# Rescheduling of the gathered-row (sparse) work inside the expert-V phase: gain load, row pacing, partial-sum adds and the ACT-queue loads that feed them

A Trainium2 kernel in raw Bass, reviewed for correctness before it was run.

## The reference

~~~python
import jax, jax.numpy as jnp
from jax import lax
import numpy as np
D_MODEL = 2048
BATCH = 1
SEQ = 256
DEPTH = 1
MEM_LEN = 256
EPS = 1e-6
GN_EPS = 1e-5
ROPE_THETA = 10000.0
HEAD_DIM = 64
ATT_Q_HEADS = 16
ATT_KV_HEADS = 2
ATT_WIDTH = ATT_Q_HEADS * HEAD_DIM
WINDOW = 128
BLOCK = 128
RET_HEADS = 4
RET_HEAD_DIM = 256
RET_WIDTH = RET_HEADS * RET_HEAD_DIM
RET_CHUNK = 128
MIX_WIDTH = ATT_WIDTH + RET_WIDTH
ATT_KV_WIDTH = ATT_KV_HEADS * HEAD_DIM
IN_COLS = ATT_WIDTH + 2 * ATT_KV_WIDTH + 4 * RET_WIDTH
XATT_HEADS = 4
XATT_HEAD_DIM = 128
XATT_WIDTH = XATT_HEADS * XATT_HEAD_DIM
PEER_HEADS = 8
PEER_N_KEYS = 128
PEER_N_EXPERTS = PEER_N_KEYS * PEER_N_KEYS
PEER_QUERY_DIM = 256
PEER_HALF_DIM = PEER_QUERY_DIM // 2
PEER_TOPK = 16
PEER_TOKEN_BLOCK = 128
kernel_name = "hymba_swa_retnet_peer_hybrid"
def rmsnorm(x, g):
    xf = x.astype(jnp.float32)
    y = xf * lax.rsqrt(jnp.mean(xf * xf, axis=-1, keepdims=True) + EPS)
    return (y * g.astype(jnp.float32)).astype(x.dtype)
def rope(x, positions):
    dh = x.shape[-1]
    inv_freq = ROPE_THETA ** (-jnp.arange(0, dh, 2, dtype=jnp.float32) / dh)
    ang = positions.astype(jnp.float32)[..., None] * inv_freq
    cos = jnp.cos(ang)[:, :, None, :]
    sin = jnp.sin(ang)[:, :, None, :]
    xf = x.astype(jnp.float32)
    x1, x2 = xf[..., : dh // 2], xf[..., dh // 2:]
    out = jnp.concatenate([x1 * cos - x2 * sin, x2 * cos + x1 * sin], axis=-1)
    return out.astype(x.dtype)
def sliding_window_attention(q, k, v, sinks):
    B, S = q.shape[0], q.shape[1]
    nb = S // BLOCK
    G = ATT_Q_HEADS // ATT_KV_HEADS
    qb = q.reshape(B, nb, BLOCK, ATT_KV_HEADS, G, HEAD_DIM)
    kb = k.reshape(B, nb, BLOCK, ATT_KV_HEADS, HEAD_DIM)
    vb = v.reshape(B, nb, BLOCK, ATT_KV_HEADS, HEAD_DIM)
    pad = ((0, 0), (1, 0), (0, 0), (0, 0), (0, 0))
    kk = jnp.concatenate([jnp.pad(kb, pad)[:, :-1], kb], axis=2)
    vv = jnp.concatenate([jnp.pad(vb, pad)[:, :-1], vb], axis=2)
    scores = jnp.einsum('bnqhgd,bnkhd->bnhgqk', qb, kk).astype(jnp.float32) * (HEAD_DIM ** -0.5)
    qi = jnp.arange(BLOCK)[:, None] + BLOCK
    ki = jnp.arange(2 * BLOCK)[None, :]
    band = (qi - ki >= 0) & (qi - ki < WINDOW)
    blk = jnp.arange(nb)[:, None, None]
    valid = band[None] & ((blk > 0) | (ki[None] >= BLOCK))
    scores = jnp.where(valid[None, :, None, None], scores, -jnp.inf)
    sink = sinks.astype(jnp.float32).reshape(ATT_KV_HEADS, G)[None, None, :, :, None, None]
    sink = jnp.broadcast_to(sink, scores.shape[:-1] + (1,))
    probs = jax.nn.softmax(jnp.concatenate([scores, sink], axis=-1), axis=-1)[..., :-1]
    out = jnp.einsum('bnhgqk,bnkhd->bnqhgd', probs.astype(v.dtype), vv)
    return out.reshape(B, S, ATT_Q_HEADS, HEAD_DIM)
def retention(q, k, v):
    B, S = q.shape[0], q.shape[1]
    C = RET_CHUNK
    nc = S // C
    qc = q.astype(jnp.float32).reshape(B, nc, C, RET_HEADS, RET_HEAD_DIM)
    kc = k.astype(jnp.float32).reshape(B, nc, C, RET_HEADS, RET_HEAD_DIM) * (RET_HEAD_DIM ** -0.5)
    vc = v.astype(jnp.float32).reshape(B, nc, C, RET_HEADS, RET_HEAD_DIM)
    log_gamma = jnp.log1p(-jnp.exp2(-5.0 - jnp.arange(RET_HEADS, dtype=jnp.float32)))
    idx = jnp.arange(C, dtype=jnp.float32)
    diff = idx[:, None] - idx[None, :]
    decay = jnp.where(diff[None] >= 0, jnp.exp(jnp.maximum(diff, 0.0)[None] * log_gamma[:, None, None]), 0.0)
    inner = jnp.einsum('bnihd,bnjhd->bnhij', qc, kc) * decay[None, None]
    inner_out = jnp.einsum('bnhij,bnjhe->bnihe', inner, vc)
    zeta = jnp.exp((C - 1 - idx)[None, :] * log_gamma[:, None])
    xi = jnp.exp((idx + 1)[None, :] * log_gamma[:, None])
    kv = jnp.einsum('bnjhd,hj,bnjhe->bnhde', kc, zeta, vc)
    chunk_decay = jnp.exp(C * log_gamma)[None, :, None, None]
    def step(state, kv_n):
        return state * chunk_decay + kv_n, state
    init = jnp.zeros((B, RET_HEADS, RET_HEAD_DIM, RET_HEAD_DIM), jnp.float32)
    _, states = lax.scan(step, init, jnp.moveaxis(kv, 1, 0))
    states = jnp.moveaxis(states, 0, 1)
    cross = jnp.einsum('bnihd,hi,bnhde->bnihe', qc, xi, states)
    return (inner_out + cross).reshape(B, S, RET_HEADS, RET_HEAD_DIM)
def hybrid_mixer(xn, positions, w_in, sinks, att_gain, ret_gain, w_out):
    B, S, _ = xn.shape
    dt = xn.dtype
    h = xn @ w_in
    splits = [ATT_WIDTH, ATT_WIDTH + ATT_KV_WIDTH, ATT_WIDTH + 2 * ATT_KV_WIDTH]
    base = ATT_WIDTH + 2 * ATT_KV_WIDTH
    splits += [base + RET_WIDTH, base + 2 * RET_WIDTH, base + 3 * RET_WIDTH]
    qa, ka, va, qr, kr, vr, gr = jnp.split(h, splits, axis=-1)
    qa = rope(qa.reshape(B, S, ATT_Q_HEADS, HEAD_DIM), positions)
    ka = rope(ka.reshape(B, S, ATT_KV_HEADS, HEAD_DIM), positions)
    va = va.reshape(B, S, ATT_KV_HEADS, HEAD_DIM)
    oa = sliding_window_attention(qa, ka, va, sinks).astype(jnp.float32)
    oa = oa * lax.rsqrt(jnp.mean(oa * oa, axis=-1, keepdims=True) + EPS)
    oa = oa.reshape(B, S, ATT_WIDTH) * att_gain.astype(jnp.float32)
    qr = rope(qr.reshape(B, S, RET_HEADS, RET_HEAD_DIM), positions)
    kr = rope(kr.reshape(B, S, RET_HEADS, RET_HEAD_DIM), positions)
    vr = vr.reshape(B, S, RET_HEADS, RET_HEAD_DIM)
    orr = retention(qr, kr, vr)
    mu = jnp.mean(orr, axis=-1, keepdims=True)
    var = jnp.mean(jnp.square(orr - mu), axis=-1, keepdims=True)
    orr = ((orr - mu) * lax.rsqrt(var + GN_EPS)).reshape(B, S, RET_WIDTH) * ret_gain.astype(jnp.float32)
    orr = orr * jax.nn.silu(gr.astype(jnp.float32))
    y = jnp.concatenate([oa, orr], axis=-1).astype(dt)
    return y @ w_out
def memory_cross_attention(xn, memn, w_xq, w_xk, w_xv, w_xo):
    B, S, _ = xn.shape
    M = memn.shape[1]
    q = (xn @ w_xq).reshape(B, S, XATT_HEADS, XATT_HEAD_DIM)
    k = (memn @ w_xk).reshape(B, M, XATT_HEADS, XATT_HEAD_DIM)
    v = (memn @ w_xv).reshape(B, M, XATT_HEADS, XATT_HEAD_DIM)
    s = jnp.einsum('bshd,bmhd->bhsm', q, k).astype(jnp.float32) * (XATT_HEAD_DIM ** -0.5)
    p = jax.nn.softmax(s, axis=-1).astype(v.dtype)
    o = jnp.einsum('bhsm,bmhd->bshd', p, v).reshape(B, S, XATT_WIDTH)
    return o @ w_xo
def peer_ffn(xn, w_pq, sub_keys, expert_u, expert_v):
    B, S, D = xn.shape
    T = B * S
    xt = xn.reshape(T, D)
    q = (xt @ w_pq).reshape(T, PEER_HEADS, 2, PEER_HALF_DIM)
    s = jnp.einsum('thpd,hpkd->thpk', q, sub_keys).astype(jnp.float32)
    s1, i1 = lax.top_k(s[:, :, 0], PEER_TOPK)
    s2, i2 = lax.top_k(s[:, :, 1], PEER_TOPK)
    cand_s = (s1[..., :, None] + s2[..., None, :]).reshape(T, PEER_HEADS, PEER_TOPK * PEER_TOPK)
    cand_i = (i1[..., :, None] * PEER_N_KEYS + i2[..., None, :]).reshape(T, PEER_HEADS, PEER_TOPK * PEER_TOPK)
    top_s, top_pos = lax.top_k(cand_s, PEER_TOPK)
    experts = jnp.take_along_axis(cand_i, top_pos, axis=-1)
    gates = jax.nn.softmax(top_s, axis=-1).astype(xn.dtype)
    nblk = T // PEER_TOKEN_BLOCK
    hk = PEER_HEADS * PEER_TOPK
    def block(args):
        xb, eb, gb = args
        u = jnp.take(expert_u, eb, axis=0)
        act = jax.nn.gelu(jnp.einsum('tkd,td->tk', u, xb), approximate=False)
        v = jnp.take(expert_v, eb, axis=0)
        return jnp.einsum('tk,tkd->td', gb * act, v)
    y = lax.map(block, (xt.reshape(nblk, PEER_TOKEN_BLOCK, D),
                        experts.reshape(nblk, PEER_TOKEN_BLOCK, hk),
                        gates.reshape(nblk, PEER_TOKEN_BLOCK, hk)))
    return y.reshape(B, S, D)
def setup_inputs(seed: int = 0) -> dict:
    key = jax.random.key(seed)
    ks = jax.random.split(key, 24)
    nrm = jax.random.normal
    f32 = jnp.float32
    def gain(k, n):
        return 1.0 + 0.02 * nrm(k, (DEPTH, n), f32)
    x = nrm(ks[0], (BATCH, SEQ, D_MODEL), f32)
    mem = nrm(ks[1], (BATCH, MEM_LEN, D_MODEL), f32)
    offsets = jax.random.randint(ks[2], (BATCH, 1), 0, 4096, dtype=jnp.int32)
    positions = offsets + jnp.arange(SEQ, dtype=jnp.int32)[None, :]
    return {
        "x": x,
        "mem": mem,
        "positions": positions,
        "mix_norm_gain": gain(ks[3], D_MODEL),
        "w_in": nrm(ks[4], (DEPTH, D_MODEL, IN_COLS), f32) * D_MODEL ** -0.5,
        "att_sinks": nrm(ks[5], (DEPTH, ATT_Q_HEADS), f32),
        "att_out_gain": gain(ks[6], ATT_WIDTH),
        "ret_out_gain": gain(ks[7], RET_WIDTH),
        "w_out": nrm(ks[8], (DEPTH, MIX_WIDTH, D_MODEL), f32) * MIX_WIDTH ** -0.5,
        "cross_norm_gain": gain(ks[9], D_MODEL),
        "mem_norm_gain": gain(ks[10], D_MODEL),
        "w_xq": nrm(ks[11], (DEPTH, D_MODEL, XATT_WIDTH), f32) * D_MODEL ** -0.5,
        "w_xk": nrm(ks[12], (DEPTH, D_MODEL, XATT_WIDTH), f32) * D_MODEL ** -0.5,
        "w_xv": nrm(ks[13], (DEPTH, D_MODEL, XATT_WIDTH), f32) * D_MODEL ** -0.5,
        "w_xo": nrm(ks[14], (DEPTH, XATT_WIDTH, D_MODEL), f32) * XATT_WIDTH ** -0.5,
        "ffn_norm_gain": gain(ks[15], D_MODEL),
        "w_peer_q": nrm(ks[16], (DEPTH, D_MODEL, PEER_HEADS * PEER_QUERY_DIM), f32) * D_MODEL ** -0.5,
        "peer_sub_keys": nrm(ks[17], (DEPTH, PEER_HEADS, 2, PEER_N_KEYS, PEER_HALF_DIM), f32) * PEER_HALF_DIM ** -0.5,
        "peer_u": nrm(ks[18], (DEPTH, PEER_N_EXPERTS, D_MODEL), f32) * D_MODEL ** -0.5,
        "peer_v": nrm(ks[19], (DEPTH, PEER_N_EXPERTS, D_MODEL), f32) * (PEER_HEADS * PEER_TOPK) ** -0.5,
        "final_norm_gain": 1.0 + 0.02 * nrm(ks[20], (D_MODEL,), f32),
    }
def reference(x, mem, positions, mix_norm_gain, w_in, att_sinks, att_out_gain, ret_out_gain, w_out,
              cross_norm_gain, mem_norm_gain, w_xq, w_xk, w_xv, w_xo, ffn_norm_gain,
              w_peer_q, peer_sub_keys, peer_u, peer_v, final_norm_gain):
    for l in range(DEPTH):
        x = x + hybrid_mixer(rmsnorm(x, mix_norm_gain[l]), positions, w_in[l], att_sinks[l],
                             att_out_gain[l], ret_out_gain[l], w_out[l])
        x = x + memory_cross_attention(rmsnorm(x, cross_norm_gain[l]), rmsnorm(mem, mem_norm_gain[l]),
                                       w_xq[l], w_xk[l], w_xv[l], w_xo[l])
        x = x + peer_ffn(rmsnorm(x, ffn_norm_gain[l]), w_peer_q[l], peer_sub_keys[l], peer_u[l], peer_v[l])
    return rmsnorm(x, final_norm_gain)
_drawn_inputs = setup_inputs
def setup_inputs(seed=0):
    import zlib
    import numpy as np
    out = dict(_drawn_inputs(seed))
    spreads = {}
    factors = {'att_sinks': 8.0,
     'att_out_gain': 4.74,
     'ret_out_gain': 8.0,
     'cross_norm_gain': 8.0,
     'mem_norm_gain': 8.0,
     'ffn_norm_gain': 52.975,
     'final_norm_gain': 8.286}
    for name, (base, spread) in spreads.items():
        noise = np.random.default_rng([zlib.crc32(name.encode()), seed]).standard_normal(out[name].shape)
        drawn = base * np.exp(spread * noise) if base else spread * noise
        out[name] = __import__('jax').numpy.asarray(drawn.astype(out[name].dtype))
    for name, factor in factors.items():
        out[name] = (out[name] * factor).astype(out[name].dtype)
    return out
~~~

## The kernel before

This version passed the check below.

Parts that the change does not touch are left out, as marked.

~~~python
from contextlib import ExitStack
import concourse.bass as bass
from concourse import mybir
F32 = mybir.dt.float32
F32R = mybir.dt.float32r
BF16 = mybir.dt.bfloat16
I32 = mybir.dt.int32
U32 = mybir.dt.uint32
ALU = mybir.AluOpType
ACT = mybir.ActivationFunctionType
AX = mybir.AxisListType.X
P = 128
T = 256
TB = T // P
D = 2048
DC = D // P
EPS = 1e-6
GN_EPS = 1e-5
HD, QH, KVH = 64, 16, 2
RH, RD = 4, 256
XH, XD = 4, 128
PH, NK, TOPK = 8, 128, 16
HP = 2 * PH
QA, KA, VA = 0, 1024, 1152
QR, KR, VR, GR = 1280, 2304, 3328, 4352
IN_COLS = 5376
PW = 1024
RAW, FIRST_LOADS = 6, 4
SPL = 3
BODY = 12
X_CHUNKS = [slice(0, 2), slice(2, 4), slice(4, 8), slice(8, 12), slice(12, 16)]
IN_TILES = [(0, 512), (512, 512), (1024, 256)] + [(QR + 512 * n, 512) for n in range(8)]
W_IN = 0
W_XK = W_IN + DC * IN_COLS // PW
W_OUT = W_XK + 8
W_XQ = W_OUT + 32
W_XV = W_XQ + 8
W_XO = W_XV + 8
W_PQ = W_XO + 8
FRONT = W_PQ + 32
U0 = FRONT
V0 = U0 + 2 * NK
END = V0 + 2 * NK
assert FRONT % BODY == 0
N_IN = 9
N_XK = N_IN + 1
N_OUT = N_XK + 4
N_XQ = N_OUT + 1
N_XV = N_XQ + 1
N_XO = N_XV + 4
N_PQ = N_XO + 4
A_X, A_MEM, A_Y, A_X1, A_MEM2, A_O, A_X2, A_NORMED = 0, 8, 16, 24, 32, 40, 44, 52
T_Y, T_X1, T_X2 = 0, 8, 16
CHUNKS_PER_BODY = BODY // 2
C_TABLES, C_GATE = 48, 54
C_ONES = C_GATE - 2
GROUPS = 3
TS = P // GROUPS
TD = T - TS
PER = -(-P // GROUPS)
TOK_PAIRS = TD // 2
RING = 3
ACT_BANKS = 3
FOLD_BODY = 10
OPENING, SPARE_BLOCKS, VECTOR_LOW = 8, 5, 8
LAST_BODY = 2 * NK // BODY - 1
RESIDUAL = (FOLD_BODY * BODY + 2, LAST_BODY * BODY + 6)
ROWS_FROM, WEIGHTS_AT_PIECE, ROWS_UNTIL = 15, 127, 234
ADDED_AT = (*range(240, 239 + GROUPS), 251)
def taken(n):
    if n < PER:
        return ROWS_FROM + n * (WEIGHTS_AT_PIECE - 6 - ROWS_FROM) // PER
    return WEIGHTS_AT_PIECE + 1 + (n - PER) * (ROWS_UNTIL - WEIGHTS_AT_PIECE) // PER
def issued(n):
    return 3 + n if n < RING else taken(n - RING) + 2
PAIRS_PER_BODY = 10
assert CHUNKS_PER_BODY % ACT_BANKS == 0 and V0 % 2 == 0 and U0 % BODY == 0
U_BODIES = 2 * NK // BODY
REST = 2 * NK - U_BODIES * BODY
BIG = NK * T
H_AT = 0
XT_AT = 4096
ANG_AT = 8192
Y_AT = TB * IN_COLS
GN_AT = Y_AT + TB * D
QAT_AT = GN_AT + D
KT_AT = QAT_AT + 8 * T
P_AT = KT_AT + 2 * T
PT_AT = P_AT + 1088
KX_AT = P_AT + 2048
VX_AT = KX_AT + 1024
CS_AT = VX_AT + 1024
DEC_AT = CS_AT + 2 * TB * 160
MASK_AT = DEC_AT + 512
ZETA_AT = MASK_AT + 256
INV_AT = ZETA_AT + 8
XI_AT, QXI_AT = VX_AT, VX_AT + 512
QRT_AT = INV_AT + 160
KRT_AT = QRT_AT + RH * 512
IT_AT = KRT_AT + 2 * 512
ST_AT = IT_AT + RH * 256
KZ_AT = ST_AT + 2 * 512
SMALL_AT = KZ_AT + 2 * 256
IDENT_AT = BIG - P
IOTA_AT = IDENT_AT - P
GAIN_AT = IOTA_AT - 6 * DC
ONES_AT = SMALL_AT + 64
DIAG_AT = ONES_AT + P
RB_AT = DIAG_AT + T
BN_AT = RB_AT + T
assert BN_AT + 64 <= GAIN_AT
MEMT_AT = QAT_AT
MEM_AT = QRT_AT
assert MEMT_AT + DC * T <= KX_AT
X1_AT, QXT_AT, TMP_AT = 0, 8192, 4096
ZH_AT = Y_AT + 48
ZL_AT = ZH_AT + DC * T
XR_AT = QRT_AT
PX_AT, PXT_AT = 4096, 6144
HEAD_BANK = (0, 1, 2, 7)
NORM_STEPS = 4
QPT_AT = 19456
C_FREE = QPT_AT // TD
SK_AT = QPT_AT + HP * T
S_AT = SK_AT + HP * P
assert ZL_AT + DC * T <= QPT_AT and ZH_AT >= QXT_AT + XH * T and TMP_AT + DC * T <= ZH_AT
TK_AT = S_AT + TB * HP * P
SEL_AT = NK * TD
PICK_AT = SEL_AT + GROUPS * P
IDX_AT = PICK_AT + 3 * PER + 1
SUMS_AT = IDX_AT + PER
XG_AT = -(-(SUMS_AT + 2 * PER) // 64) * 64
LATE_AT = XG_AT + D
assert SK_AT <= SEL_AT and SUMS_AT + 2 * PER <= TK_AT and LATE_AT + ACT_BANKS * TD <= GAIN_AT
SS, VAR, ROOT, R = 0, 10, 20, 30
N_X, N_MEM, N_X1, N_X2, N_LAST = 0, 2, 4, 6, 8
A_SS, A_VAR, A_ROOT, A_R = 40, 72, 104, 136
R_VAR, R_ROOT, R_R = 168, 176, 184
MX, RV, UNREAD = 192, 216, 232
CM, NM, SM, CR, SC = 40, 48, 56, 64, 72
LAST_SS = 76
SPARSE_R, ONE = 233, 234
TOP = 80
# ... lines 144 to 146 left out
PI = 3.14159250
def hymba_layer(nc, x, mem, x_t, mem_t, pos, gain_cols, gain_rows, w_front, w_u, w_v, sub_keys, sinks,
                ident_d, iota_d, mask_d, decay_d, zeta_d, xi_d, inv_d, u_rows, v_rows, sparse_d, x2_dram, x2t_dram, out, out_rows):
    ctx = ExitStack()
    with ctx:
        def sb(name, shape, dt=F32):
            return ctx.enter_context(nc.sbuf_tensor(name, shape, dt))
        def sem(name):
            return ctx.enter_context(nc.semaphore(name))
        in_big = ExitStack()
        in_big.enter_context(nc.sbuf_tensor("below_z", [P, ZH_AT], F32))
        zh = in_big.enter_context(nc.sbuf_tensor("zh", [P, DC, T], F32R))
        zl = in_big.enter_context(nc.sbuf_tensor("zl", [P, DC, T], F32R))
# ... lines 160 to 167 left out
        i2_table = of_u.enter_context(nc.sbuf_tensor("i2_table", [P, T], F32))
        hot2_rows = of_u.enter_context(nc.sbuf_tensor("hot2_rows", [P, 2, 2, 2, P], F32R))
        of_u.enter_context(nc.sbuf_tensor("hot_skew", [P, 16], F32))
        hot1_row = of_u.enter_context(nc.sbuf_tensor("hot1_row", [P, 2, P], F32R))
# ... lines 172 to 175 left out
        x_parts = first.enter_context(nc.sbuf_tensor("x_parts", [P, 2, DC, T], F32R))
# ... lines 177 to 180 left out
        ps = ctx.enter_context(nc.psum_tensor("ps", [P, 8, 512], F32))
# ... lines 182 to 184 left out
        def at(off, *dims):
# ... lines 186 to 193 left out
            if len(dims) == 4:
                v = v.rearrange("p (a b c d) -> p a b c d", a=dims[0], b=dims[1], c=dims[2])
            return v
        ident = at(IDENT_AT, P)
        IOTA_F32 = at(IOTA_AT, P)
        H = at(H_AT, TB, IN_COLS)
        Y = at(Y_AT, TB, D)
        QAT = at(QAT_AT, 8, T)
        KT = at(KT_AT, KVH, T)
        PR = at(P_AT, 1088)
        PT = at(PT_AT, 8, P)
        KX = at(KX_AT, XH, T)
        VX = at(VX_AT, TB, XH * XD)
        CS = at(CS_AT, 2, TB, 160)
        DEC = at(DEC_AT, RH, P)
        MASK = at(MASK_AT, 2, P)
        ZETA = at(ZETA_AT, RH)
        XI = at(XI_AT, RH, P)
        QXI = at(QXI_AT, 2, 2, P)
        INV = at(INV_AT, 160)
        QRT = at(QRT_AT, RH, 2, T)
        KRT = at(KRT_AT, 2, 2, T)
        IT = at(IT_AT, RH, TB, P)
        ST = at(ST_AT, 2, 2, RD)
        KZ = at(KZ_AT, 2, RD)
        SINK = at(SMALL_AT, QH)
        POSI = at(SMALL_AT + 16, TB).bitcast(I32)
        POSF = at(SMALL_AT + 18, TB)
        NEG_SINK = at(SMALL_AT + 24, QH)
        ANG = at(ANG_AT, 3, TB * 160)
        TURN = at(ANG_AT + 1280, 2, TB * 160).bitcast(I32)
        XT = at(XT_AT, DC, T)
        XT_SQ, X_SUM = at(Y_AT, DC, T), at(QAT_AT, T)
        MEMT = at(MEMT_AT, DC, T)
        GAIN = at(GAIN_AT, 6, DC)
        ONES = at(ONES_AT, P)
        DIAG = at(DIAG_AT, TB, P)
        RB = at(RB_AT, T)
        BN = at(BN_AT, TB * RH, 6)
        MV = at(BN_AT + 48, TB * RH, 2)
        TMP = at(TMP_AT, DC, T)
        X1 = at(X1_AT, TB, D)
        XR = at(XR_AT, TB, D)
        QXT = at(QXT_AT, XH, T)
        WARM = at(QRT_AT, 512)
        PX = at(PX_AT, XH * TB, T)
        PXT = at(PXT_AT, XH, TB, T)
        QPT = at(QPT_AT, HP, T)
        SK = at(SK_AT, HP, NK)
        S = at(S_AT, TB * PH, 2 * NK)
        W = at(0, NK, TD)
        SEL = at(SEL_AT, GROUPS, P)
        PICK = at(PICK_AT, 3 * PER + 1)
        PICK_GATE, PICK_R = at(PICK_AT + 2 * PER, PER), at(PICK_AT + 3 * PER, 1)
        IDX, SUMS, WEIGHTS = (at(IDX_AT + k * PER, PER) for k in range(3))
        X_GAINED = at(XG_AT, D)
        X_S = x2_back[:, 0]
        ROW = [x2_back[:, 1], gather_low[:, 0], gather_low[:, 1]]
        X2_BACK = [x2_back[:, h, 0:8 * TD].rearrange("p (a b) -> p a b", a=8) for h in range(2)]
        FIRST = X2_BACK[0]
        LATE = at(LATE_AT, ACT_BANKS, TD)
        SUM_SQ, ONE_SQ = (at(LATE_AT + k * TD, TD) for k in range(2))
        Y_S, ADDEND = X_GAINED[0:TS], [ROW[1 + k % 2][0:TS] for k in range(GROUPS + 1)]
        SQ, OUT = at(0, DC, TD), at(DC * TD, DC, TD)
        SECOND = at(2 * DC * TD, 8, TD)
        LAST_VAR, LAST_ROOT, LAST_R = (at(10240 + k * TD, TD) for k in range(3))
        LAST_T, LAST_R_PS = ps[:, 1, 0:TD], ps[:, 2, 0:TD]
        LAST_ONES = at(12288, P)
# ... lines 262 to 272 left out
        sparse_in, x_s_in, gain_s_in, last_gain_s_in = sem("sparse_in"), sem("x_s_in"), sem("gain_s_in"), sem("last_gain_s_in")
        group_in, group_added = [sem(f"group_in{i}") for i in range(GROUPS)], sem("group_added")
        row_in = [sem(f"row_in{i}") for i in range(RING)]
        picks, rows_taken, residual_due, residual_in = sem("picks"), sem("rows_taken"), sem("residual_due"), sem("residual_in")
        sparse_gelu, sparse_out = sem("sparse_gelu"), sem("sparse_out")
        ones_ready, sq_act, last_sums = sem("ones_ready"), sem("sq_act"), sem("last_sums")
# ... lines 279 to 311 left out
        def act_source(first_count, m):
            if first_count == A_X:
                return XT[:, m, :]
            if first_count in (A_MEM, A_MEM2):
                return MEMT[:, m, :]
            return ps[:, pair_bank(first_count, m // 2), m % 2 * T:(m % 2 + 1) * T]
        gain_of = {A_X: 0, A_MEM: 1, A_MEM2: 1, A_Y: 2, A_X1: 3, A_X2: 4}
        freed_by = {A_MEM: W_XK - 8, A_Y: W_XK, A_X1: W_XQ - 8, A_MEM2: W_XQ, A_NORMED: W_PQ - 1}
        def low_of_u(i, j):
            return lo_done, i * BODY + (U0 + j + 1)
        def low_of_v(i, j):
            if isinstance(i, int) and i == 0 and j < OPENING:
                return lo_done, V0 + j + 1
            return lo_v_done, i * BODY + (j - OPENING + 1)
        block = ctx.enter_context(nc.Block())
        @block.sync
# ... lines 328 to 380 left out
        def _(pool):
# ... lines 382 to 412 left out
            def gather(n):
                if n < RING:
                    pool.wait_ge(used, V0)
                else:
                    pool.wait_ge(rows_taken, n - RING + 1)
                nc.gpsimd.indirect_dma_start(ROW[n % RING], None, u_rows if n < PER else v_rows,
                                             bass.IndirectOffsetOnAxis(IDX[:, n % PER:n % PER + 1].bitcast(I32), 0)
                                             ).then_inc(row_in[n % RING], 16)
            asked = 0
            for j in range(2 * NK):
                if j < OPENING:
                    rest_of_v(j)
                if j == 3:
                    pool.wait_ge(picks, 1)
                while asked < 2 * PER and j >= issued(asked):
                    gather(asked)
                    asked += 1
            assert asked == 2 * PER
            pool.wait_ge(glo_done, 2 * NK)
            for c in range(8):
# ... lines 433 to 441 left out
        def _(act):
# ... lines 443 to 590 left out
                for what, k in ACT_POINTS.get(U0 + j, ()):
                    do[what](k)
                if j == 4:
                    act.wait_ge(x2_out, 16)
                if j % 2 == 1 and j >= 5:
                    gelu(0, j // 2 - 2)
            def body(i):
                for j in range(BODY):
                    high(j, i, U0)
                    if j % 2 == 1:
                        gelu(i * CHUNKS_PER_BODY - ACT_BANKS, j // 2 - 2 + ACT_BANKS)
            with act.Fori(1, C_TABLES // CHUNKS_PER_BODY - 1) as i:
                body(i)
            act.wait_ge(top_ready, 1)
            act.dma_start(SEL, sparse_d.rearrange("p (a b) -> p a b", a=GROUPS)).then_inc(sparse_in, 16)
            GE = at(TK_AT, TB * PH, TOPK)
            nc.scalar.activation(GE, GE, ACT.Exp).then_inc(top_exp, 1)
            body(C_TABLES // CHUNKS_PER_BODY - 1)
            with act.Fori(C_TABLES // CHUNKS_PER_BODY, C_GATE // CHUNKS_PER_BODY) as i:
                body(i)
            with act.Fori(C_GATE // CHUNKS_PER_BODY, NK // CHUNKS_PER_BODY) as i:
                for j in range(BODY):
                    high(j, i, U0)
                    if j % 2 == 1:
                        gelu_in_place(i * CHUNKS_PER_BODY - ACT_BANKS, j // 2 - 2 + ACT_BANKS)
            for j in range(NK // CHUNKS_PER_BODY * BODY, 2 * NK):
                high(j, 0, U0)
                if j % 2 == 1:
                    gelu_in_place(0, j // 2 - 2)
            def high_v(i, j):
                high(j, i, V0)
            def gated_high(k0, j):
                nc.scalar.activation(gate_parts[:, j % SPL, 0, 0:TD], W[:, k0 + j, :], ACT.Copy).then_inc(ghi_done, 1)
            high_v(0, 0)
            gelu_in_place(0, NK - 2)
            act.wait_ge(gated, TOK_PAIRS)
            gated_high(0, 0)
            gated_high(0, 1)
            high_v(0, 1)
            act.wait_ge(used, V0)
            gelu_in_place(0, NK - 1)
            high_v(0, 2)
            gated_high(0, 2)
            def load_addend(k):
                source = x2_dram if k == GROUPS - 1 else X_GAINED[(k + 1) * TS:(k + 2) * TS, :]
                act.dma_start(ADDEND[k], source).then_inc(group_in[k], 16)
            def load_back(h):
                act.dma_start(X2_BACK[h], x2t_dram[:, 8 * h:8 * h + 8, :]).then_inc(x2_in, 16)
            for j in range(3, BODY):
                high_v(0, j)
                if j == 4:
                    act.wait_ge(act_taken, NK)
                if j == 3:
                    for g in range(GROUPS):
                        act.dma_start(X_S[g * TS:(g + 1) * TS, :], x2_dram).then_inc(x_s_in, 16)
                if j == 6:
                    act.dma_start(X_GAINED, gain_rows[0].partition_broadcast(P)).then_inc(gain_s_in, 16)
                gated_high(0, j)
            with act.Fori(1, FOLD_BODY - 1) as i:
                for j in range(BODY):
                    high_v(i, j)
                    gated_high(i * BODY, j)
            for j in range(BODY):
                high_v(FOLD_BODY - 1, j)
                gated_high((FOLD_BODY - 1) * BODY, j)
                if j == 6:
                    load_back(0)
            for j in range(BODY):
                high_v(FOLD_BODY, j)
                gated_high((FOLD_BODY * BODY + j) % NK - j, j)
                if j == 5:
                    act.wait_ge(rows_taken, PER)
                    nc.scalar.activation(WEIGHTS, SUMS, ACT.Gelu, scale=PICK_R).then_inc(sparse_gelu, 1)
            with act.Fori(FOLD_BODY + 1, LAST_BODY - 1) as i:
                for j in range(BODY):
                    high_v(i, j)
                    gated_high(i * BODY - NK, j)
            for j in range(BODY):
                high_v(LAST_BODY - 1, j)
                gated_high((LAST_BODY - 1) * BODY - NK, j)
                if j == 8:
                    act.wait_ge(rows_taken, 2 * PER)
                    load_addend(0)
                    load_addend(1)
            for j in range(BODY):
                high_v(LAST_BODY, j)
                gated_high(LAST_BODY * BODY - NK, j)
                if j == 0:
                    load_back(1)
                if j == 3:
                    for k in range(2, GROUPS):
                        act.wait_ge(group_added, k - 1)
                        load_addend(k)
                    act.wait_ge(group_added, GROUPS - 1)
                    act.dma_start(ADDEND[GROUPS], gain_rows[1].partition_broadcast(TS)).then_inc(last_gain_s_in, 16)
            for j in range(2 * NK // BODY * BODY, 2 * NK):
                high_v(0, j)
                gated_high(-NK, j)
                for c in range((j % 4) * 2, (j % 4) * 2 + 2):
                    act.wait_ge(first_squared, c + 1)
                    nc.scalar.activation(FIRST[:, c, :], FIRST[:, c, :], ACT.Copy, scale=GAIN[:, 5, c:c + 1]).then_inc(first_gained, 1)
            root(10, VAR + N_LAST, ROOT + N_LAST, 1)
            nc.scalar.activation(stats[:, UNREAD:UNREAD + 1], stats[:, VAR + N_LAST:VAR + N_LAST + 1], ACT.Abs_reciprocal_sqrt)
            act.wait_ge(glo_done, 2 * NK)
            for c in range(8):
                act.wait_ge(second_joined, c + 1)
                nc.scalar.activation(SQ[:, c, :], SECOND[:, c, :], ACT.Square).then_inc(sq_act, 1)
            act.wait_ge(var_ready, 11)
            nc.scalar.activation(LAST_ROOT, LAST_VAR, ACT.Abs_reciprocal_sqrt).then_inc(root_ready, 1)
            for count, m0, m1 in ((1, 0, 2), (2, 2, SPARE_BLOCKS)):
                act.wait_ge(y_first, count)
                act.dma_start(out[:, m0:m1, :], OUT[:, m0:m1, :]).then_inc(out_done, 16)
        @block.vector
        def _(dve):
            n = [0]
            def step(ins):
                n[0] += 1
                ins.then_inc(dve_step, 1)
                dve.wait_ge(dve_step, n[0])
            def inverse_root(count, var, rt, to, cols, ready=None, scratch=None):
                v, t, r = stats[:, var:var + cols], stats[:, rt:rt + cols], stats[:, to:to + cols]
                dve.wait_ge(root_ready, count)
                if scratch is not None:
                    nc.vector.reciprocal(ps[:, scratch, 0:cols], t)
                step(nc.vector.reciprocal(r, t))
                if scratch is not None:
                    t = ps[:, scratch, 0:cols]
                    step(nc.vector.tensor_tensor(t, t, r, ALU.mult))
                    step(nc.vector.tensor_tensor(t, t, v, ALU.mult))
                    step(nc.vector.tensor_scalar(t, t, -0.5, 1.5, ALU.mult, ALU.add))
                    ins = nc.vector.tensor_tensor(r, t, r, ALU.mult)
                    if ready is None:
                        step(ins)
                    else:
                        ins.then_inc(ready, 1)
                    return
                step(nc.vector.tensor_tensor(t, r, r, ALU.mult))
                step(nc.vector.tensor_tensor(t, t, v, ALU.mult))
                step(nc.vector.tensor_scalar(t, t, -0.5, 1.5, ALU.mult, ALU.add))
                ins = nc.vector.tensor_tensor(r, r, t, ALU.mult)
                if ready is None:
                    step(ins)
                else:
                    ins.then_inc(ready, 1)
            def variances(which):
                if which == N_X:
                    dve.wait_ge(x_sums_out, 1)
                    sums = ps[:, 6, 0:TB]
                else:
# ... lines 740 to 800 left out
            def turned(t, heads, half, tab, out):
# ... lines 802 to 816 left out
                for tb in range(TB):
                    for k, op in ((0, ALU.subtract), (1, ALU.add)):
                        ins = out(tb, k, x[tb][:, :, k, :], crossed[tb][:, :, k, :], op)
                return ins
            def in_tile(t):
                c0, w = IN_TILES[t]
# ... lines 823 to 830 left out
                if t == 2:
                    def twice(tb, k, x, other, op):
                        to = at(P_AT + tb * KVH * P, KVH, 2, HD)[:, :, :, k * HD // 2:(k + 1) * HD // 2]
                        shape = [P, KVH, 2, HD // 2]
                        return nc.vector.tensor_tensor(to, x.unsqueeze(2).broadcast_to(shape), other.unsqueeze(2).broadcast_to(shape), op)
                    ins = turned(t, KVH, HD // 2, 0, twice)
                elif t < 7:
                    half, tab = (HD // 2, 0) if t < 2 else (RD // 2, 32)
                    def in_place(tb, k, x, other, op):
                        to = H[:, tb, c0:c0 + w].rearrange("p (n two f) -> p n two f", two=2, f=half)
                        return nc.vector.tensor_tensor(to[:, :, k, :], x, other, op)
                    ins = turned(t, w // (2 * half), half, tab, in_place)
                ins.then_inc(tile_out, 1)
# ... lines 844 to 905 left out
            SQA = at(GN_AT, 2, 1024)
# ... lines 907 to 1032 left out
            def quarter(q):
                return slice(q * DC // NORM_STEPS, (q + 1) * DC // NORM_STEPS)
            def joined(q):
                step(nc.vector.tensor_tensor(TMP[:, quarter(q), :], zh[:, quarter(q), :], zl[:, quarter(q), :], ALU.add))
# ... lines 1037 to 1081 left out
            def small(*dims):
# ... lines 1083 to 1087 left out
                o += m
                return v
            ROWS = TB * PH
            GE = small(ROWS, TOPK)
            CH = small(2, ROWS * TOPK)
# ... lines 1093 to 1097 left out
            LOW = -3.0e38
# ... lines 1099 to 1171 left out
            join(0, c)
            step(nc.vector.tensor_copy(PICK, ps[:, 7, 0:3 * PER + 1]))
            step(nc.vector.scalar_tensor_tensor(IDX, PICK[:, 0:PER], float(NK), PICK[:, PER:2 * PER], ALU.mult, ALU.add))
            nc.vector.tensor_copy(IDX.bitcast(I32), IDX).then_inc(picks, 1)
            assert c == C_TABLES and C_ONES - c == 4
# ... lines 1177 to 1199 left out
            def gate_step(i, j, left=PAIRS_PER_BODY):
# ... lines 1201 to 1204 left out
                if j % 6 == 5:
                    return
                if q < left:
                    dve.wait_ge(gate_mat, g + 1)
# ... lines 1209 to 1214 left out
                if q >= left:
                    return
                dve.wait_ge(act_taken, i * CHUNKS_PER_BODY + (C_ONES + 1 + j // 2))
                dve.wait_ge(joined_parts, g + 1)
# ... lines 1219 to 1245 left out
            def row_taken(n):
                dve.wait_ge(row_in[n % RING], 16 * (n // RING + 1))
                row, k = ROW[n % RING], n % PER
                weight = WEIGHTS[:, k:k + 1]
                if n < PER:
                    ins = nc.vector.tensor_tensor_reduce(row, row, X_GAINED, 1.0, 0.0, ALU.mult, ALU.add, SUMS[:, k:k + 1])
                elif k == 0:
                    ins = nc.vector.tensor_scalar(X_GAINED, row, weight, None, ALU.mult)
                else:
                    dve.wait_ge(rows_taken, n)
                    ins = nc.vector.scalar_tensor_tensor(X_GAINED, row, weight, X_GAINED, ALU.mult, ALU.add)
                ins.then_inc(rows_taken, 1)
            def add_group(k):
                dve.wait_ge(group_in[k], 16)
                if k:
                    dve.wait_ge(group_added, k)
                nc.vector.tensor_tensor(Y_S, Y_S, ADDEND[k], ALU.add).then_inc(group_added, 1)
            for k in range(takes_done, NK - 1):
                take_chunk(0, k, TOK_PAIRS)
                if k + 2 < NK - 1:
                    join(0, k + 2)
            v_step(0, split=False)
            join(0, NK - 1)
            take_chunk(0, NK - 1, TOK_PAIRS)
            v_step(1, split=False)
            done = 0
            def joined_block(c, to, done):
                nc.vector.reduce_sum(to[:, c, :], ps[:, c, 0:2 * TD].rearrange("p (h t) -> p t h", h=2), AX).then_inc(done, 1)
            def first_block(c):
                if c < 7:
                    dve.wait_ge(block_done, c + 1)
                else:
                    dve.wait_ge(used, V0 + NK)
                joined_block(c, FIRST, first_joined)
            def square_first(c):
                dve.wait_ge(first_joined, c + 1)
                if c == 0:
                    nc.vector.tensor_tensor(SUM_SQ, FIRST[:, c, :], FIRST[:, c, :], ALU.mult).then_inc(first_squared, 1)
                    return
                step(nc.vector.tensor_tensor(ONE_SQ, FIRST[:, c, :], FIRST[:, c, :], ALU.mult))
                dve.wait_ge(first_squared, c)
                nc.vector.tensor_tensor(SUM_SQ, SUM_SQ, ONE_SQ, ALU.add).then_inc(first_squared, 1)
            def add_residual(h, pair):
                dve.wait_ge(residual_due, 4 * h + pair + 1)
                two = slice(2 * pair, 2 * pair + 2)
                nc.vector.tensor_tensor(ps[:, two, 0:TD], ps[:, two, 0:TD], X2_BACK[h][:, two, :], ALU.add).then_inc(residual_in, 1)
            for j in range(2, 2 * NK):
                if j == NK + 1:
                    first_block(0)
                    first_block(1)
                v_step(j, split=j >= OPENING)
                if j == NK + 1:
                    for c in range(2, 8):
                        first_block(c)
                if j > NK + BODY and j % BODY == 0 and j // BODY - FOLD_BODY - 2 < 8:
                    square_first(j // BODY - FOLD_BODY - 2)
                for h in range(2):
                    if 0 < j - RESIDUAL[h] <= 4:
                        if j == RESIDUAL[h] + 1:
                            dve.wait_ge(x2_in, 16 * (h + 1))
                        add_residual(h, j - RESIDUAL[h] - 1)
                if j == 13:
                    dve.wait_ge(x_s_in, 16 * GROUPS)
                    dve.wait_ge(gain_s_in, 16)
                    filled = slice(0, GROUPS * TS)
                    step(nc.vector.tensor_tensor(X_GAINED[filled], X_S[filled], X_GAINED[filled], ALU.mult))
                if j == WEIGHTS_AT_PIECE:
                    assert done == PER
                    dve.wait_ge(sparse_gelu, 1)
                    step(nc.vector.tensor_tensor(WEIGHTS, WEIGHTS, PICK_GATE, ALU.mult))
                while done < 2 * PER and j >= taken(done):
                    row_taken(done)
                    done += 1
                if j in ADDED_AT:
                    add_group(ADDED_AT.index(j))
                if j == 252:
                    dve.wait_ge(group_added, GROUPS)
                    step(nc.vector.tensor_tensor_reduce(ADDEND[GROUPS - 1], Y_S, Y_S, 1.0, 0.0, ALU.mult, ALU.add,
                                                        stats[0:TS, SPARSE_R:SPARSE_R + 1]))
                    nc.vector.tensor_scalar(stats[:, VAR + N_LAST:VAR + N_LAST + 1], stats[:, SPARSE_R:SPARSE_R + 1], 1.0 / D, EPS,
                                            ALU.mult, ALU.add).then_inc(var_ready, 1)
            assert done == 2 * PER
            dve.wait_ge(glo_done, 2 * NK)
            dve.wait_ge(first_squared, 8)
            nc.vector.memset(LAST_ONES, 1.0).then_inc(ones_ready, 1)
            inverse_root(10, VAR + N_LAST, ROOT + N_LAST, R + N_LAST, 1)
            dve.wait_ge(last_gain_s_in, 16)
            nc.vector.scalar_tensor_tensor(Y_S, Y_S, stats[0:TS, R + N_LAST:R + N_LAST + 1], ADDEND[GROUPS],
                                           ALU.mult, ALU.mult).then_inc(sparse_out, 1)
            for c in range(8):
                dve.wait_ge(block_done, 7 + c + 1)
                joined_block(c, SECOND, second_joined)
            dve.wait_ge(last_sums, 1)
            nc.vector.tensor_scalar(LAST_VAR, ps[:, 0, 0:TD], 1.0 / D, EPS, ALU.mult, ALU.add).then_inc(var_ready, 1)
            dve.wait_ge(root_ready, 11)
            step(nc.vector.tensor_tensor(LAST_T, LAST_ROOT, LAST_ROOT, ALU.mult))
            step(nc.vector.scalar_tensor_tensor(LAST_T, LAST_T, -0.5, LAST_VAR, ALU.mult, ALU.mult))
            nc.vector.scalar_tensor_tensor(LAST_R, LAST_T, 1.5, LAST_ROOT, ALU.add, ALU.mult).then_inc(last_root_ready, 1)
            step(nc.vector.scalar_tensor_tensor(LAST_R_PS, LAST_T, 1.5, LAST_ROOT, ALU.add, ALU.mult))
            for some in (slice(8, 10), slice(10, 13), slice(13, 16)):
                dve.wait_ge(second_gained, some.stop - 8)
                nc.vector.tensor_tensor(OUT[:, some, :], OUT[:, some, :],
                                        LAST_R_PS.unsqueeze(1).broadcast_to([P, some.stop - some.start, TD]), ALU.mult).then_inc(y_out, 1)
            dve.wait_ge(first_gained, 8)
            rest = slice(SPARE_BLOCKS, 8)
            nc.vector.tensor_tensor(OUT[:, rest, :], FIRST[:, rest, :],
                                    LAST_R_PS.unsqueeze(1).broadcast_to([P, 8 - SPARE_BLOCKS, TD]), ALU.mult).then_inc(y_out, 1)
        @block.tensor
        def _(pe):
            def transpose_pair(v, b, rows, counts):
                for ready, count in counts:
                    pe.wait_ge(ready, count)
                for c in range(2):
                    for tb in range(TB):
                        m = 2 * b + c
                        ins = nc.tensor.transpose(ps[:, pair_bank(v, b), (c * TB + tb) * P:(c * TB + tb + 1) * P],
                                                  rows[:, tb, m * P:(m + 1) * P], ident)
# ... lines 1363 to 1368 left out
            def three(out_ap, sh, sl, mh, ml, start, stop):
                nc.tensor.matmul(out_ap, sh, mh, start=start, stop=False)
                nc.tensor.matmul(out_ap, sh, ml, start=False, stop=False)
                return nc.tensor.matmul(out_ap, sl, mh, start=False, stop=stop)
            def rows_piece(n, c0, width, last_chunk, banks, at_chunk=0, half_done=None, midway=()):
                if n:
# ... lines 1375 to 1666 left out
            CH = at(TK_AT + 256, 2, T)
            GE = at(TK_AT, T)
# ... lines 1669 to 1674 left out
            for k, src in enumerate((CH[:, 0, last], CH[:, 1, last], GE[:, last])):
                for g in range(GROUPS):
                    w = min(PER, P - g * PER)
                    nc.tensor.matmul(ps[:, 7, k * PER:k * PER + w], SEL[:, g, :], src[:, g * PER:g * PER + w],
                                     start=g == 0, stop=g == GROUPS - 1, skip_group_check=True)
            for g in range(GROUPS):
                ins = nc.tensor.matmul(ps[:, 7, 3 * PER:3 * PER + 1], SEL[:, g, :], stats[:, R + N_X2 + 1:R + N_X2 + 2],
                                       start=g == 0, stop=g == GROUPS - 1)
            ins.then_inc(table_T, 1)
            with pe.Fori(C_TABLES // CHUNKS_PER_BODY, C_GATE // CHUNKS_PER_BODY) as i:
# ... lines 1685 to 1707 left out
            def v_block(s, c, first=False, last=False):
                cols = slice(c * P, (c + 1) * P)
                g = (s - V0) % SPL
                nc.tensor.matmul(ps[:, c, 0:2 * TD], whi[:, s, cols], gate_parts[:, g, :, 0:TD],
                                 start=first, stop=False, skip_group_check=True)
                return nc.tensor.matmul(ps[:, c, TD:2 * TD], wlo[:, s, cols], gate_parts[:, g, 0, 0:TD],
                                        start=False, stop=last, skip_group_check=True)
            def v_ready(i, j):
# ... lines 1716 to 1792 left out
BATCH = [(g, tb, h0, h1, w) for g in range(KVH) for tb, h0, h1, w in
         ((0, 8 * g, 8 * g + 8, P), (1, 8 * g, 8 * g + 4, 2 * P), (1, 8 * g + 4, 8 * g + 8, 2 * P))]
TILE_END = []
for _c, _w in IN_TILES:
    TILE_END.append((TILE_END[-1] if TILE_END else W_IN) + DC * _w // PW)
def _half(t, h):
    return TILE_END[t] - 8 + 4 * h + 3
PE_POINTS = {_half(3, 0): [("qk", 0)], _half(3, 1): [("qk", 1), ("s", 0)]}
for _b in range(7):
# ... lines 1802 to 1812 left out
ACT_POINTS = {}
# ... lines 1814 to 1865 left out
DVE_ORDER = [("tile", 0), ("tile", 1), ("memory", 0), ("tile", 2), ("rb", 0), ("qk", 0), ("tile", 3), ("qk", 1), ("sin", 0)]
# ... lines 1867 to 1884 left out
def pair_bank(v, b):
    return b % 4 if v == A_X2 else 4 + (b + 2) % 4 if v == A_Y else 4 + b % 4
def _pieces(w, width):
    per = PW // width
    k = w.shape[0] // P // per
    return w.reshape(k, per, P, width).transpose(0, 2, 1, 3).reshape(k, P, PW)
def kernel(**inputs):
    import numpy as np
# ... lines 1893 to 1895 left out
    def tiles(w):
        return [_pieces(w[:, c:c + 512], 512) for c in range(0, w.shape[1], 512)]
    w_in = a["w_in"][0]
    front = [_pieces(w_in[:, c:c + w], w) for c, w in IN_TILES]
# ... lines 1900 to 1914 left out
    by_chunk = [g.reshape(DC, P).T for g in (a["mix_norm_gain"][0], a["mem_norm_gain"][0],
                                             np.concatenate([a["att_out_gain"][0], a["ret_out_gain"][0]]),
                                             a["cross_norm_gain"][0], a["ffn_norm_gain"][0], a["final_norm_gain"])]
    sparse = np.stack([(i[None, :] // TS == g) & (i[:, None] == P - TS + i[None, :] % TS) for g in range(GROUPS)], 1).reshape(P, -1)
    arrays = {
        "x": a["x"], "mem": a["mem"],
# ... lines 1921 to 1926 left out
        "c_ident": np.eye(P, dtype=np.float32), "c_iota": np.tile(i.astype(np.float32), (P, 1)),
        "c_mask": np.where(mask, 0.0, -1e30).astype(np.float32).reshape(P, 2 * P),
        "c_decay": decay.astype(np.float32).transpose(1, 0, 2).reshape(P, RH * P),
        "c_zeta": zeta.astype(np.float32), "c_xi": np.tile(xi.T.astype(np.float32).reshape(1, RH * P), (P, 1)),
# ... lines 1931 to 1935 left out
    args = [nc.dram_tensor(f"in_{k}", v.shape, mybir.dt.from_np(v.dtype), kind="ExternalInput").ap()
            for k, v in arrays.items()]
    x2_dram = nc.dram_tensor("x2_scratch", (TS, D), F32, kind="Internal").ap()
    x2t_dram = nc.dram_tensor("x2t_scratch", (P, DC, TD), F32, kind="Internal").ap()
    out = nc.dram_tensor("out_0", (P, DC, TD), F32, kind="ExternalOutput").ap()
    out_rows = nc.dram_tensor("out_1", (TS, D), F32, kind="ExternalOutput").ap()
    hymba_layer(nc, *args, x2_dram, x2t_dram, out, out_rows)
    r = run_bass_kernel_spmd(nc, [{f"in_{k}": v for k, v in arrays.items()}], core_ids=[0])
    dense = r.results[0]["out_0"].transpose(2, 1, 0).reshape(TD, D)
    return np.concatenate([dense, r.results[0]["out_1"]])[None]
~~~

## The change

The 42 tokens handled by gathered expert rows share the Vector engine with the dense expert-V pieces. The change starts that row work earlier, by loading the gain at piece 3 and forming the gained input at piece 8. It also lets the row work run longer, with rows spread over pieces 9 to 122 and 128 to 238. The partial-sum adds and the ACT-queue loads that supply them move later, so that neither engine should stall on the other near the end.

~~~diff
--- before.py
+++ after.py
@@ -64,13 +64,13 @@
 FOLD_BODY = 10
 OPENING, SPARE_BLOCKS, VECTOR_LOW = 8, 5, 8
 LAST_BODY = 2 * NK // BODY - 1
 RESIDUAL = (FOLD_BODY * BODY + 2, LAST_BODY * BODY + 6)
-ROWS_FROM, WEIGHTS_AT_PIECE, ROWS_UNTIL = 15, 127, 234
-ADDED_AT = (*range(240, 239 + GROUPS), 251)
+GAINED_AT, ROWS_FROM, WEIGHTS_AT_PIECE, ROWS_UNTIL = 8, 9, 127, 240
+ADDED_AT = (*range(244, 242 + 2 * GROUPS - 2, 2), 251)
 def taken(n):
     if n < PER:
-        return ROWS_FROM + n * (WEIGHTS_AT_PIECE - 6 - ROWS_FROM) // PER
+        return ROWS_FROM + n * (WEIGHTS_AT_PIECE - 2 - ROWS_FROM) // PER
     return WEIGHTS_AT_PIECE + 1 + (n - PER) * (ROWS_UNTIL - WEIGHTS_AT_PIECE) // PER
 def issued(n):
     return 3 + n if n < RING else taken(n - RING) + 2
 PAIRS_PER_BODY = 10
@@ -642,9 +642,8 @@
                     act.wait_ge(act_taken, NK)
                 if j == 3:
                     for g in range(GROUPS):
                         act.dma_start(X_S[g * TS:(g + 1) * TS, :], x2_dram).then_inc(x_s_in, 16)
-                if j == 6:
                     act.dma_start(X_GAINED, gain_rows[0].partition_broadcast(P)).then_inc(gain_s_in, 16)
                 gated_high(0, j)
             with act.Fori(1, FOLD_BODY - 1) as i:
                 for j in range(BODY):
@@ -667,21 +666,22 @@
                     gated_high(i * BODY - NK, j)
             for j in range(BODY):
                 high_v(LAST_BODY - 1, j)
                 gated_high((LAST_BODY - 1) * BODY - NK, j)
-                if j == 8:
-                    act.wait_ge(rows_taken, 2 * PER)
-                    load_addend(0)
-                    load_addend(1)
             for j in range(BODY):
                 high_v(LAST_BODY, j)
                 gated_high(LAST_BODY * BODY - NK, j)
                 if j == 0:
                     load_back(1)
-                if j == 3:
+                if j == 1:
+                    act.wait_ge(rows_taken, 2 * PER)
+                    load_addend(0)
+                    load_addend(1)
+                if j == 6:
                     for k in range(2, GROUPS):
                         act.wait_ge(group_added, k - 1)
                         load_addend(k)
+                if j == 8:
                     act.wait_ge(group_added, GROUPS - 1)
                     act.dma_start(ADDEND[GROUPS], gain_rows[1].partition_broadcast(TS)).then_inc(last_gain_s_in, 16)
             for j in range(2 * NK // BODY * BODY, 2 * NK):
                 high_v(0, j)
@@ -1303,9 +1303,9 @@
                     if 0 < j - RESIDUAL[h] <= 4:
                         if j == RESIDUAL[h] + 1:
                             dve.wait_ge(x2_in, 16 * (h + 1))
                         add_residual(h, j - RESIDUAL[h] - 1)
-                if j == 13:
+                if j == GAINED_AT:
                     dve.wait_ge(x_s_in, 16 * GROUPS)
                     dve.wait_ge(gain_s_in, 16)
                     filled = slice(0, GROUPS * TS)
                     step(nc.vector.tensor_tensor(X_GAINED[filled], X_S[filled], X_GAINED[filled], ALU.mult))
~~~

## The check

The check is the build for the chip, then a run in the instruction-level simulator with its race detector on. The run must end, and the outputs must be finite and agree with the reference within bounds. The ways it can end:

A. it passes
B. a data race: two accesses to the same memory (SBUF, PSUM or DRAM) that nothing orders, a PSUM bank conflict among them
C. a semaphore race: a wait that different increments can meet, or an increment or clear that is not ordered with a wait and can change what the wait sees
D. deadlock or hang: instructions wait on each other for ever, whether the build finds the cycle, the simulator stops, or the run times out
E. NaN or inf turns up in an output or on the way
F. wrong values: finite, but they differ from the reference by more than the check allows
G. a read of memory that was never written or still holds another tile's data, or an access out of bounds
H. the build refuses the kernel: no space, an operand or instruction that the hardware rules do not allow, or a check of the builder such as low-precision accumulation
I. the chip stops the program with an error

## The review, before the run

Constants: GROUPS = 3, TS = 42, TD = 214, PER = 43, RING = 3, BODY = 12, LAST_BODY = 20 (pieces 240 to 251).

**Row pacing.** `taken(0)` = 9, after the gained input is formed at `GAINED_AT` = 8. `taken(42)` = 9 + 42·116//43 = 122, so `assert done == PER` at 127 holds. ACT waits `rows_taken` ≥ 43 at piece 125, and DVE waits `sparse_gelu` at 127, so that order is sound. `taken(84)` = 235 and `taken(85)` = 238. `issued(85)` = `taken(82)` + 2 = 232, so all 86 gathers are issued. Gathers still wait for `rows_taken` before reusing a ring slot.

**Earlier X_GAINED load.** The load now precedes `act.wait_ge(act_taken, NK)`. X_GAINED spans columns 28096 to 30144, over the old S, GE and part of CH. LATE begins at 30144, so live activations are untouched. ACT has already passed `act.wait_ge(used, V0)`, which puts PE's table matmuls on GE and CH in the past. DVE still waits `gain_s_in` and all three `x_s_in` loads. This looks safe.

**load_back(1) before the rows wait.** X2_BACK[1] and ROW[0] are both `x2_back[:, 1]`. The wait on `rows_taken` ≥ 86 used to sit at piece 236. It is now at 241, after `load_back(1)` at 240. ROW[0]'s last reader is row 84, at piece 235. With three `gate_parts` slots, ACT's piece 240 should follow PE's release of piece 237, which needs DVE's `v_step(237)`, issued after row 84. The Trainium skill's TensorE page calls the DVE queue strict FIFO. `inverse_root` already lets one `step` cover the unmarked reciprocal before it. The order is therefore indirect but probably accepted; the lines of `high` and `v_step` are not shown, so some race risk stays.

**Addend loads.** ADDEND[0] and ADDEND[1] are loaded after `rows_taken` ≥ 86 at piece 241, which DVE reaches at 238. ADDEND[2] reuses ROW[1] after `group_added` ≥ 1. ADDEND[3] reuses ROW[2] after `group_added` ≥ 2. Buffer reuse is correct if all the adds happen.

**Adds: the least trusted place.** Three adds are needed: groups 1 and 2, then the residual.
- The old tuple was `(*range(240, 242), 251)` = (240, 241, 251), three entries.
- The new one is `(*range(244, 242 + 2 * GROUPS - 2, 2), 251)`. The stop is 242 + 6 − 2 = 246, and 246 is excluded.
- So ADDED_AT = (244, 251), only two entries. The spacing suggests 244, 246, 251 was meant.

DVE runs `add_group(ADDED_AT.index(j))`, so it calls `add_group(0)` at 244 and `add_group(1)` at 251. `add_group(2)` is never emitted, and `group_added` can never pass 2.

At j == 252, DVE executes `dve.wait_ge(group_added, GROUPS)`, which needs 3. No other shown code increments that semaphore, so this wait cannot be met.

The engines probably jam sooner. In LAST_BODY at j == 8, piece 248, ACT executes `act.wait_ge(group_added, GROUPS - 1)`, needing 2. The second increment comes at DVE's piece 251, after `v_step(249)` to `v_step(251)`. Those steps need ACT's high parts for pieces 249 to 251, which sit behind the blocked wait. ACT and DVE then wait on each other, PE starves, and the raw-weight loads stop. The skill's hang-debugging page names unsatisfiable semaphore waits first among kernel-level causes.

No shown assertion checks `len(ADDED_AT)`, so the build most likely lets it through to the run. The residual adds at 247 to 250 and `x2_in` counts (16 and 32) are unaffected. No dtype or shape changes, and wrong values cannot surface because the output is never reached.

Chances: A 1%, B 5%, C 1%, D 90%, E 0.5%, F 1%, G 0.5%, H 1%, I 0%.

Forecast: D

## The result

The version deadlocked.

~~~text
DeadlockException: Deadlock detected!
simulate(): machine quiescent with 13 timeline(s) still parked — deadlock:
  core 0 I-12820: parked on SemWait { wait: SyncWait { sync_type: semaphore, id: 228, ant_name: Some("glo_done"), wait_mode: sem_ge_imm, wait_value: Some(250), wait_reg: None }, receive_overhead_ns: 12 }
  core 0 I-2827: parked on SemWait { wait: SyncWait { sync_type: semaphore, id: 134, ant_name: Some("group_added"), wait_mode: sem_ge_imm, wait_value: Some(2), wait_reg: None }, receive_overhead_ns: 4 }
  core 0 I-383: parked on SemWait { wait: SyncWait { sync_type: semaphore, id: 108, ant_name: Some("lo_v_done"), wait_mode: sem_ge_imm, wait_value: Some(242), wait_reg: None }, receive_overhead_ns: 0 }
  core 0 I-6198: parked on SemWait { wait: SyncWait { sync_type: semaphore, id: 106, ant_name: Some("hi_done"), wait_mode: sem_ge_imm, wait_value: Some(686), wait_reg: None }, receive_overhead_ns: 7 }
  core 0 I-6200: parked on DeviceAcquire { device: Engine { engine: DVE, component: WAIT_STAGE }, role: OTHER, parts: DeviceParts { mask: 65535, mode: 0 } }
  core 0 I-6202: parked on DeviceAcquire { device: Engine { engine: DVE, component: WAIT_STAGE }, role: OTHER, parts: DeviceParts { mask: 65535, mode: 0 } }
  core 0 I-6204: parked on DeviceAcquire { device: Engine { engine: DVE, component: WAIT_STAGE }, role: OTHER, parts: DeviceParts { mask: 65535, mode: 0 } }
  core 0 I-6206: parked on DeviceAcquire { device: Engine { engine: DVE, component: WAIT_STAGE }, role: OTHER, parts: DeviceParts { mask: 65535, mode: 0 } }
  core 0 I-6208: parked on DeviceAcquire { device: Engine { engine: DVE, component: WAIT_STAGE }, role: OTHER, parts: DeviceParts { mask: 65535, mode: 0 } }
  core 0 I-6210: parked on DeviceAcquire { device: Engine { engine: DVE, component: WAIT_STAGE }, role: OTHER, parts: DeviceParts { mask: 65535, mode: 0 } }
  core 0 I-6212: parked on DeviceAcquire { device: Engine { engine: DVE, component: WAIT_STAGE }, role: OTHER, parts: DeviceParts { mask: 65535, mode: 0 } }
  core 0 I-6214: parked on DeviceAcquire { device: Engine { engine: DVE, component: WAIT_STAGE }, role: OTHER, parts: DeviceParts { mask: 65535, mode: 0 } }
  core 0 I-975: parked on SemWait { wait: SyncWait { sync_type: semaphore, id: 228, ant_name: Some("glo_done"), wait_mode: sem_ge_imm, wait_value: Some(256), wait_reg: None }, receive_overhead_ns: 8 }
  Core 0: DVE waits for ACT, ACT waits for DVE.
  The program has branches, so an instruction said to be still to come may never run.
[cut]
~~~

## The repair

A later version passed the same check. Against the failing version:

~~~diff
--- before.py
+++ after.py
@@ -60,19 +60,19 @@
 PER = -(-P // GROUPS)
 TOK_PAIRS = TD // 2
 RING = 3
 ACT_BANKS = 3
 FOLD_BODY = 10
 OPENING, SPARE_BLOCKS, VECTOR_LOW = 8, 5, 8
 LAST_BODY = 2 * NK // BODY - 1
 RESIDUAL = (FOLD_BODY * BODY + 2, LAST_BODY * BODY + 6)
 GAINED_AT, ROWS_FROM, WEIGHTS_AT_PIECE, ROWS_UNTIL = 8, 9, 127, 240
-ADDED_AT = (*range(244, 242 + 2 * GROUPS - 2, 2), 251)
+ADDED_AT = (*range(244, 242 + 2 * GROUPS, 2), 251)
 def taken(n):
     if n < PER:
         return ROWS_FROM + n * (WEIGHTS_AT_PIECE - 2 - ROWS_FROM) // PER
     return WEIGHTS_AT_PIECE + 1 + (n - PER) * (ROWS_UNTIL - WEIGHTS_AT_PIECE) // PER
 def issued(n):
     return 3 + n if n < RING else taken(n - RING) + 2
 PAIRS_PER_BODY = 10
 assert CHUNKS_PER_BODY % ACT_BANKS == 0 and V0 % 2 == 0 and U0 % BODY == 0
 U_BODIES = 2 * NK // BODY
~~~

## Why

**The fault** is one line, `ADDED_AT = (*range(244, 242 + 2 * GROUPS - 2, 2), 251)`. `GROUPS` is 3, so the stop is 246 and the range yields only 244. `ADDED_AT` is (244, 251). The old line, `(*range(240, 239 + GROUPS), 251)`, gave (240, 241, 251). With a step of 2, the stop written in the change leaves `GROUPS - 2` entries before 251 where `GROUPS - 1` are needed.

The tuple is both the schedule and the count. DVE runs `add_group(ADDED_AT.index(j))` under `if j in ADDED_AT:`. It therefore emits `add_group(0)` at piece 244 and `add_group(1)` at 251, and never `add_group(2)`.

**Code order on ACT.** In `LAST_BODY` (20, first piece 240):
- `j == 6` is piece 246. There `act.wait_ge(group_added, k - 1)` runs with k = 2 and needs 1.
- `j == 8` is piece 248. There `act.wait_ge(group_added, GROUPS - 1)` needs 2, after `high_v` and `gated_high` of piece 248.
- `high_v` of piece 249 comes only after that wait.

**Code order on DVE.** The add at 244 comes first, then `v_step` of 245 to 250. `v_step` of 251 follows, and only after it the second add.

**The cycle.** The add at 244 brings `group_added` to 1, which lets ACT past piece 246. At piece 248 ACT waits for the second add, which sits behind DVE's `v_step(249)`. That step waits for ACT's high part of piece 249, which sits behind ACT's wait.

**The message fits.** A wait on `group_added` for 2 occurs in the emitted code shown only at ACT's piece 248, since `add_group(2)` would have been the other place. `V0` is 436, so the wait on `hi_done` for 686 is 436 + 249 + 1, the high part of piece 249. This assumes one increment per piece, and that `v_step` of a piece waits for that piece's high part, because the lines of `high` and `v_step` are left out. By `low_of_v`, `lo_v_done` at 242 is also piece 249, since 249 − 8 + 1 = 242. Eight more entries queue for the DVE wait stage, and the tool states "DVE waits for ACT, ACT waits for DVE."

**A second consequence, never reached.** `dve.wait_ge(group_added, GROUPS)` at j == 252 needs 3, and only two adds exist. Breaking the cycle alone would leave that wait unmet (not run). The residual in `ADDEND[2]` would also go unadded.

**The repair** changes the stop to `242 + 2 * GROUPS`, which is 248, so `ADDED_AT` is (244, 246, 251). The add at 246 raises `group_added` to 2. It needs only high parts that ACT issues before its wait at 248. `add_group(2)` at 251 uses the load ACT issued at 246 and raises the count to 3, which meets the wait at 252. The missing work is restored, so this is a cure and not a silenced check.

**Lines with nothing to do with it.** The repaired version keeps `GAINED_AT`, the new row pacing, the earlier `X_GAINED` load and the moved addend loads unchanged, and it passed. With the adds at 244, 246 and 251, the moved `group_added` waits at `j == 6` and `j == 8` are met.

**Not settled.** The output does not name the engines parked on `lo_v_done` and on the two `glo_done` values. They are taken to be starved followers of the cycle.

## On a chip

A chip would hang too: ACT would wait for an increment that DVE can issue only after work ACT has not yet done, and the count of 3 would never be reached in any case. This rests on the kernel's own order of waits and on the Trainium skill's "Debugging Trainium Hangs", which names unsatisfiable semaphore waits as a cause of kernel hangs; no chip run is shown.

## The review in hindsight

The review was right in letter and cause. The step that decided it was evaluating the tuple: "The stop is 242 + 6 − 2 = 246, and 246 is excluded", hence two entries where three adds are required.

It then did not stop at the unmet wait of 3 at j == 252. It asked which wait is reached first and found ACT's wait for 2 at piece 248, ahead of the high part of piece 249 that DVE needs. The run confirms this with parked waits for `group_added` at 2 and `hi_done` at 686.

Its main open doubt was the race risk of `load_back(1)` before the `rows_taken` wait; it gave data races 5% in all. The repaired version keeps that order and passed, so the indirect ordering satisfied the check.

## What to carry to other kernels

When a schedule is a tuple whose length decides how often an operation is emitted, write its elements out and compare the count with every wait on the semaphore those operations increment. A changed step in `range` needs its stop recomputed, and an assertion such as `len(ADDED_AT) == GROUPS` would have refused this one before any run (not run). When waits move between two engines that feed each other, place each wait and the increment it needs in code order, piece by piece, to see whether either engine must pass the other's wait first.
